# A change to a kernel

A Trainium2 kernel in raw Bass. Each change is traced through the code before it is run; then its result is given, and at the end why.

## The inputs

From the reference program:

~~~python
D_MODEL = 1024
BATCH = 1
SEQ = 256
DEPTH = 1
N_HEADS = 8
HEAD_DIM = 64
ATTN_WIDTH = N_HEADS * HEAD_DIM
KV_RANK = 128
IDX_HEADS = 8
IDX_DIM = 64
TOPK_MAX = 256
Q_BLOCK = 128
CHUNK = 128
GMLP_GROUPS = 4
GMLP_GROUP_DIM = 128
GMLP_WIDTH = GMLP_GROUPS * GMLP_GROUP_DIM
NUM_BUCKETS = 32
MAX_DISTANCE = 128
N_GROUPS = 4
EXPERTS_PER_GROUP = 8
N_EXPERTS = N_GROUPS * EXPERTS_PER_GROUP
TOP_K_INNER = 2
D_FF_EXPERT = 256
EPS = 1e-6
IN_SIZES = (ATTN_WIDTH, KV_RANK, IDX_HEADS * IDX_DIM, IDX_DIM, IDX_HEADS, GMLP_WIDTH, GMLP_WIDTH, D_MODEL, D_MODEL)
IN_COLS = ATTN_WIDTH + KV_RANK + IDX_HEADS * IDX_DIM + IDX_DIM + IDX_HEADS + 2 * GMLP_WIDTH + 2 * D_MODEL
DEPTH_2 = 2
D_RG = D_MODEL
RG_HEADS = 8
RG_HEAD_DIM = D_RG // RG_HEADS
D_ML = D_MODEL
ML_HEADS = 4
ML_HEAD_DIM = D_ML // ML_HEADS
D_MIX = D_RG + D_ML
D_IN = 2 * D_RG + 3 * D_ML
CONV_WIDTH = 4
RG_C = 8.0
ML_CHUNK = 128
_drawn_inputs = setup_inputs
def setup_inputs(seed=0):
    out = dict(first_inputs(seed))
    for name, value in second_inputs(seed + 1).items():
        if name != "x":
            out[name + "_2"] = value
    return out
def setup_inputs(seed=0):
    import zlib
    import numpy as np
    out = dict(_drawn_inputs(seed))
    spreads = {}
    factors = {'kv_norm_g': 4.859,
     'ln_v_g': 8.0,
     'ln_v_b': 8.0,
     'b_spatial': 8.0,
     'norm2_g': 3.461,
     'router_group_b': 3.947,
     'router_expert_b': 3.647,
     'final_norm_g': 5.505,
     'norm_g_2': 8.0,
     'rg_conv_b_2': 6.334,
     'rg_w_a_2': 3.06,
     'rg_b_a_2': 8.0,
     'rg_b_x_2': 8.0,
     'ml_conv_b_2': 8.0,
     'ml_w_if_2': 8.0,
     'ml_norm_g_2': 8.0,
     'final_g_2': 2.854}
    for name, (base, spread) in spreads.items():
        noise = np.random.default_rng([zlib.crc32(name.encode()), seed]).standard_normal(out[name].shape)
        drawn = base * np.exp(spread * noise) if base else spread * noise
        out[name] = __import__('jax').numpy.asarray(drawn.astype(out[name].dtype))
    for name, factor in factors.items():
        out[name] = (out[name] * factor).astype(out[name].dtype)
    return out
~~~

## The kernel

This version passes the check below. Parts that the changes do not touch are left out, as marked.

~~~python
from contextlib import ExitStack
import numpy as np
import concourse.bass as bass
from concourse import mybir
F32 = mybir.dt.float32
ALU = mybir.AluOpType
ACT = mybir.ActivationFunctionType
AX = mybir.AxisListType
P = 128
T = 256
TT = T // P
D = 1024
KB = D // P
HEADS, HD = 8, 64
RANK = 128
TOPK = min(256, T // 4)
BUCKETS = 32
GROUPS, GDIM = 4, 128
EG, EPG = 4, 8
EXPERTS = EG * EPG
FF = 256
EPS = 1e-6
LAYERS = 2
MLH, MLD = 4, 256
TAPS = 4
PAD = TAPS - 1
XW = T + 4
VW = MLD + 1
CW = 256
RING = 6
BIG = 1e30
MASKED, TAKEN = -1e38, -3e38
SCALE = HD ** -0.5
IDX_SCALE = (8 ** -0.5) * (64 ** -0.5)
C_Q, C_CKV, C_QI, C_KI, C_WI, C_U, C_V, C_GA, C_GB = 0, 512, 640, 1152, 1216, 1224, 1736, 2248, 3272
V_NORM, V_ADA, V_RCW, V_MCW, V_RCB, V_BA, V_BX, V_LAM = 0, 8, 32, 64, 96, 104, 112, 120
LOG1P = [1.0 / k for k in (17, 15, 13, 11, 9, 7, 5, 3)]
class Banks:
    def __init__(self, banks, done, free):
        self.banks, self.done, self.free = banks, done, free
        self.put, self.got, self.names = 0, 0, {}
    def acquire(self, pe, name=None):
        n = self.put
        self.put += 1
        self.names[name] = n + 1
        if n >= len(self.banks):
            pe.wait_ge(self.free, n + 1 - len(self.banks))
        return self.banks[n % len(self.banks)]
    def take(self, eng):
        n = self.got
        self.got += 1
        eng.wait_ge(self.done, n + 1)
        return self.banks[n % len(self.banks)]
    def upto(self, name):
        return self.names[name]
class Chain:
    def __init__(self, eng, sem):
        self.eng, self.sem, self.count = eng, sem, {}
    def __call__(self, ins, sem=None):
        sem = sem or self.sem
        n = self.count.get(sem.name, 0) + 1
        self.count[sem.name] = n
        ins.then_inc(sem, 1)
        self.eng.wait_ge(sem, n)
def build(nc, a, out):
    with ExitStack() as ctx:
        def sb(name, shape):
            return ctx.enter_context(nc.sbuf_tensor(name, shape, F32))
        def sem(name):
            return ctx.enter_context(nc.semaphore(name))
        psum = [ctx.enter_context(nc.psum_tensor(f"bank{i}", [P, 512], F32)) for i in range(8)]
        ring = [sb(f"ring{i}", [P, KB * CW]) for i in range(RING)]
        x = sb("x", [P, TT, D])
        hT = sb("hT", [P, KB, T])
        tmp = sb("tmp", [P, 2048])
        rxp = sb("rxp", [P, KB * XW])
        mxp = sb("mxp", [P, KB * XW])
        s0, s1, s2, s3, s4 = (sb(f"s{i}", [P, MLH * 2 * VW]) for i in range(5))
        z0, z1, s5, s6, s7 = (sb(n, [P, 2048]) for n in ("z0", "z1", "s5", "s6", "s7"))
# ... lines 80 to 82 left out
        oth_t = sb("oth", [P, 2048])
# ... lines 84 to 90 left out
        colA = sb("colA", [P, 32])
# ... lines 92 to 95 left out
        small = sb("small", [P, 64])
# ... lines 97 to 109 left out
        comb = sb("comb", [P, TT, EXPERTS])
        rt = sb("rt", [P, 128])
        desc = sb("desc", [P, EPG])
        m8 = sb("m8", [P, 8])
        lneg, labs, lsp, ly, lt = (lam[:, i, :, :] for i in range(5))
        squares = s7[:, :].rearrange("p (t d) -> p t d", t=TT)
        xn = tmp[:, :].rearrange("p (t d) -> p t d", t=TT)
        qT = s0[:, 0:1024].rearrange("p (b t) -> p b t", b=4)
# ... lines 118 to 153 left out
        heT = s5[:, 0:1024].rearrange("p (e b t) -> p e b t", e=2, b=2)
        thg = s5[:, 1024:2048].rearrange("p (e n) -> p e n", e=2)
        sg = s6[:, 0:512]
        gfin = gateB
        rxv = rxp[:, :].rearrange("p (b t) -> p b t", b=KB)
        mxv = mxp[:, :].rearrange("p (b t) -> p b t", b=KB)
        def v8(s):
            return s[:, 0:2048].rearrange("p (b t) -> p b t", b=KB)
# ... lines 162 to 179 left out
        relscr = nc.dram_tensor("rel_scratch", (HEADS, 512), F32)
        relscr_ap = relscr.ap() if hasattr(relscr, "ap") else relscr
        diag = bass.AP(relscr_ap.tensor, 0, [[1, P], [512, HEADS], [1, T]])
        def bcast(ap, n):
            return bass.AP(ap.tensor, ap.offset, [[0, P], [1, n]])
        A = Banks(psum[0:4], sem("a_done"), sem("a_free"))
        B = Banks(psum[4:8], sem("b_done"), sem("b_free"))
        slot_full = [sem(f"slot_full{i}") for i in range(RING)]
        chunk_used = sem("chunk_used")
        s_act, s_dve, s_pool = sem("act_step"), sem("dve_step"), sem("pool_step")
        S = {n: sem(n) for n in (
# ... lines 191 to 196 left out
            "rg_root", "mconv_ready", "mtanh_ready", "mc_ready", "pads_ready", "lf_wanted", "lf_ready",
            "row_wanted", "row_ready", "kw_ready", "hh_ready", "hq_ready", "y_ready",
            "adab_loaded", "layer_done", "sp_wanted", "sp_ready", "csil_wanted", "csil_tanh", "hT_ready", "ln_loaded",
            "z_used", "rg_done", "oth_ready", "ckv_ready", "rstd_used", "hb_ready")}
        def cols_of(w, c, n=CW):
            return w[:, c:c + n].rearrange("(k p) c -> p k c", p=P)
        w_in = a["w_in"][0]
        chunks = []
        def add(*parts):
            chunks.append(parts)
        full = lambda t: t[:, :].rearrange("p (k c) -> p k c", k=KB)
        def colpart(lo, n):
            return lambda t: full(t)[:, :, lo:lo + n]
# ... lines 210 to 226 left out
        def addt(*parts):
            tail.append(parts)
# ... lines 229 to 247 left out
        E0 = NB1
        L0 = NB1 + 3 * EXPERTS
        block = ctx.enter_context(nc.Block())
        nparts = [len(c) for c in chunks] + [1] * (3 * EXPERTS) + [len(c) for c in tail]
        fill_value, filled = [], [0] * RING
# ... lines 253 to 257 left out
        def _(pe):
            state = {"n": 0, "free": 0}
            def chunk(k=None):
                n = state["n"]
                state["n"] += 1
                pe.wait_ge(slot_full[n % RING], fill_value[n])
                return ring[n % RING]
            def tr(dst, src, k=P):
                return pe.transpose(dst, src, ident[0:k, 0:k])
            def transpose_x(ready, tag):
                pe.wait_ge(S["xn_ready"], ready)
                for kb in range(KB):
                    b = B.acquire(pe, f"hT{tag}{kb}")
                    for tt in range(TT):
                        m = tr(b[:, tt * P:(tt + 1) * P], xn[:, tt, kb * P:(kb + 1) * P])
                    m.then_inc(B.done, 1)
            def projT(w, m, rhs, pool, name=None, nk=KB, k0=0):
                b = pool.acquire(pe, name)
                for kb in range(nk):
                    mm = pe.matmul(b[:, 0:T], w[:, (k0 + kb) * CW + m * P:(k0 + kb) * CW + (m + 1) * P], rhs[:, kb, :],
                                   start=(kb == 0), stop=(kb == nk - 1))
                mm.then_inc(pool.done, 1)
                return mm
            def used(pool=A, mm=None):
                if mm is None:
                    chunk_free.append((pool.done, pool.put))
                else:
                    state["free"] += 1
                    mm.then_inc(chunk_used, 1)
                    chunk_free.append((chunk_used, state["free"]))
# ... lines 288 to 366 left out
            def gate_job():
                if not gate_jobs:
                    return
                j, m = gate_jobs.pop(0)
                if m == 0:
                    gst["w"] = chunk()
                projT(gst["w"], m, hT, A, f"g{2 * j + m}")
                if m == 1:
                    used()
            for h in range(HEADS + 1):
                gate_job()
                if h < HEADS:
                    o = (h % 2) * 64
                    for tt in range(TT):
# ... lines 381 to 385 left out
                        pe.matmul(b[:, 0:ns], qT[o:o + 64, h // 2, tt * P:(tt + 1) * P], kvT[o:o + 64, h // 2, 0:ns],
                                  start=False, stop=True).then_inc(B.done, 1)
                gate_job()
                if h >= 1:
# ... lines 390 to 395 left out
                    tr(b[:, P:2 * P], pn[1][:, 0:P])
                    tr(b[:, 2 * P:3 * P], pn[1][:, P:2 * P]).then_inc(A.done, 1)
                    pe.wait_ge(A.free, A.upto(f"pT{g}"))
                    b = A.acquire(pe, f"o{g}")
# ... lines 400 to 437 left out
            NR = EG + EXPERTS
# ... lines 439 to 441 left out
                              start=(kb == 0), stop=False)
                mm = pe.matmul(b[:, tt * NR:(tt + 1) * NR], ones[0:1, :], rt_b[0:1, :], start=False, stop=True)
            mm.then_inc(B.done, 1)
            pe.wait_ge(B.free, B.upto("router"))
            pe.wait_ge(A.free, A.put)
            def gate_up(e, par, wg, wu):
                if not isinstance(e, int) or e >= 2:
                    pe.wait_ge(S["he_ready"], e - 1)
                for w, bank, done in ((wg, psum[par], S["gate_done"]), (wu, psum[2 + par], S["gu_done"])):
                    pe.wait_ge(slot_full[w[0]], w[1])
                    wt = ring[w[0]]
                    for m in range(2):
                        for kb in range(KB):
                            mm = pe.matmul(bank[:, m * T:(m + 1) * T], wt[:, kb * CW + m * P:kb * CW + (m + 1) * P],
                                           hT[:, kb, :], start=(kb == 0), stop=(kb == KB - 1))
                    mm.then_inc(done, 1)
            def down(e, par, wd):
                pe.wait_ge(S["he_ready"], e + 1)
                if not isinstance(e, int) or e >= 1:
                    pe.wait_ge(S["down_out"], e * 4)
                pe.wait_ge(slot_full[wd[0]], wd[1])
                wt = ring[wd[0]][:, :].rearrange("p (k c) -> p k c", k=2)
                for tt in range(TT):
                    for hf in range(2):
                        for k in range(2):
                            mm = pe.matmul(psum[4 + 2 * tt + hf][:, :], heT[:, par, k, tt * P:(tt + 1) * P],
                                           wt[:, k, hf * 512:(hf + 1) * 512], start=(k == 0), stop=(k == 1))
                        mm.then_inc(S["down_done"], 1)
            def at(n):
                return n % RING, fill_value[n]
            def at_i(n0, i):
                return n0 % RING, i * 16 + fill_value[n0]
            gate_up(0, 0, at(E0), at(E0 + 1))
            with pe.Fori(0, (EXPERTS - 2) // 2) as i:
                for j in range(2):
                    n0 = E0 + 2 + 3 * j
                    gate_up(i * 2 + (j + 1), (j + 1) % 2, at_i(n0, i), at_i(n0 + 1, i))
                    down(i * 2 + j, j, at_i(n0 + 2, i))
            n0 = E0 + 2 + 3 * (EXPERTS - 2)
            gate_up(EXPERTS - 1, 1, at(n0), at(n0 + 1))
            down(EXPERTS - 2, 0, at(n0 + 2))
            down(EXPERTS - 1, 1, at(n0 + 3))
            state["n"] = L0
            G, U, Dn = (lambda e: (S["gate_done"], e + 1)), (lambda e: (S["gu_done"], e + 1)), \
                (lambda e: (S["down_done"], 4 * e + 4))
# ... lines 487 to 490 left out
            assert len(chunk_free) == L0
            pe.wait_ge(S["down_out"], 4 * EXPERTS)
            for l in range(LAYERS):
                pe.wait_ge(S["csil_ready"], 1)
# ... lines 495 to 508 left out
                for j in range(4):
# ... lines 510 to 513 left out
                    pe.matmul(b[:, 0:CW], ones[0:1, :], adab[0:1, j * CW:(j + 1) * CW], start=False,
                              stop=True).then_inc(A.done, 1)
                    used()
                transpose_x(3 + l, f"L{l}")
# ... lines 518 to 524 left out
                for h in range(KB):
                    pe.wait_ge(S["conv_ready"], l * KB + h + 1)
                    b = A.acquire(pe, f"ri{l}{h}")
                    pe.matmul(b[:, 0:T], w[:, h, 0:P], rxc[:, h, :], start=True, stop=True)
                    pe.matmul(b[:, T:2 * T], w[:, h, P:2 * P], rxc[:, h, :], start=True, stop=True).then_inc(A.done, 1)
                used()
                for name in ("rz", "mx"):
# ... lines 532 to 538 left out
                def headT(w, src, name):
                    for h in range(MLH):
                        b = A.acquire(pe, f"{name}{l}{h}")
                        for m in range(2):
                            for k in range(2):
                                mm = pe.matmul(b[:, m * T:(m + 1) * T], w[:, 2 * h + k, m * P:(m + 1) * P],
                                               src(2 * h + k), start=(k == 0), stop=(k == 1))
                        mm.then_inc(A.done, 1)
# ... lines 547 to 661 left out
            def load(n, parts):
                if n >= RING:
                    sp.wait_ge(*chunk_free[n - RING])
                for dst, src in parts:
                    sp.dma_start(dst(ring[n % RING]), src).then_inc(slot_full[n % RING], 16)
            for n, parts in enumerate(chunks):
                load(n, parts)
            def expert_part(e, kind):
                k = 2 if kind == "w_down" else KB
                return (lambda t: t[:, :].rearrange("p (k c) -> p k c", k=k),
                        a[kind][0, e].rearrange("(k p) c -> p k c", p=P))
# ... lines 673 to 702 left out
        def _(act):
            step = Chain(act, s_act)
            f = act.activation
            def roots(n, view):
                act.wait_ge(S["root_wanted"], n)
                step(f(view, view, ACT.Sqrt), S["root_ready"])
            def sumsq():
                for tt in range(TT):
                    step(f(squares[:, tt, :], x[:, tt, :], ACT.Square, accum_out=small[:, tt:tt + 1]), S["ssq_ready"])
            def out_copy(dst, n, func=ACT.Copy, **k):
                b = A.take(act)
                step(f(dst, b[:, 0:n], func, **k), A.free)
            act.wait_ge(S["x_loaded"], 32)
            sumsq()
            roots(1, small[:, 2:4])
            act.wait_ge(B.free, B.upto("colA"))
            step(f(csil[:, :], colA[:, 17:25], ACT.Tanh, scale=0.5), S["csil_tanh"])
            for tt in range(TT):
# ... lines 721 to 751 left out
            def gate_job():
                if gates:
                    t, m = gates.pop(0)
                    out_copy(t[:, m, :], T, ACT.Tanh, scale=0.5)
# ... lines 756 to 783 left out
                        step(f(rt[:, 12:16], src, ACT.Exp, accum_out=rt[:, 7:8]), S["exp_ready"])
                    else:
                        step(f(rt[:, 24:32], src, ACT.Exp), S["exp_ready"])
            def gate_tanh(e, par):
                act.wait_ge(S["gu_done"], e + 1)
                if isinstance(e, int) and e < 2:
                    pass
                else:
                    act.wait_ge(S["he_ready"], e - 1)
                f(thg[:, par, :], psum[par][:, :], ACT.Tanh, scale=0.5).then_inc(S["tanh_gate"], 1)
            gate_tanh(0, 0)
            gate_tanh(1, 1)
            with act.Fori(1, EXPERTS // 2) as i:
                for j in range(2):
                    gate_tanh(i * 2 + j, j)
            act.wait_ge(S["down_out"], 4 * EXPERTS)
            sumsq()
            roots(5, small[:, 2:4])
# ... lines 802 to 825 left out
                def silu_part(dst, th_dst, name):
                    for m in range(KB):
                        b = A.take(act)
                        step(f(dst[:, m, :], b[:, 0:T], ACT.Copy))
                        step(f(th_dst[:, m, :], b[:, 0:T], ACT.Tanh, scale=0.5), A.free)
# ... lines 831 to 904 left out
        def _(v):
            step = Chain(v, s_dve)
            tsc, stt, tten = v.tensor_scalar, v.scalar_tensor_tensor, v.tensor_tensor
            roots_n = {"n": 0, "ssq": 0}
            def rstd(dst, src, scale):
                roots_n["n"] += 1
                step(tsc(dst, src, scale, EPS, ALU.mult, ALU.add), S["root_wanted"])
                v.wait_ge(S["root_ready"], roots_n["n"])
                step(v.reciprocal(dst, dst))
            def norm_x(out_view):
                roots_n["ssq"] += 2
                v.wait_ge(S["ssq_ready"], roots_n["ssq"])
                rstd(small[:, 2:4], small[:, 0:2], 1.0 / D)
            def take_hT(scale, shift=None):
                for kb in range(KB):
                    b = B.take(v)
                    if shift is None:
                        step(tsc(hT[:, kb, :], b[:, 0:T], scale[:, kb:kb + 1], None, ALU.mult), B.free)
                    else:
                        step(tsc(hT[:, kb, :], b[:, 0:T], scale[:, kb:kb + 1], shift[:, kb:kb + 1], ALU.mult, ALU.add),
                             B.free)
            def log1p(dst, e, y, t):
                step(tsc(t, e, 2.0, None, ALU.add))
                step(v.reciprocal(t, t))
                step(tten(y, e, t, ALU.mult))
                step(tten(t, y, y, ALU.mult))
                step(tsc(dst, t, LOG1P[0], None, ALU.mult))
                for c in LOG1P[1:]:
                    step(stt(dst, dst, c, t, ALU.add, ALU.mult))
                step(stt(dst, dst, 1.0, y, ALU.add, ALU.mult))
                step(tsc(dst, dst, 2.0, None, ALU.mult))
            norm_x(None)
            for tt in range(TT):
                ins = tsc(xn[:, tt, :], x[:, tt, :], small[:, 2 + tt:3 + tt], None, ALU.mult)
                step(ins, S["xn_ready"]) if tt == 1 else step(ins)
# ... lines 940 to 1019 left out
                    b = B.take(v)
                    xs = x[:, tt, j * CW:(j + 1) * CW]
                    step(stt(xs, b[:, 0:CW], 0.5, xs, ALU.mult, ALU.add), B.free)
            norm_x(None)
            for tt in range(TT):
                ins = tsc(xn[:, tt, :], x[:, tt, :], small[:, 2 + tt:3 + tt], None, ALU.mult)
                step(ins, S["xn_ready"]) if tt == 1 else step(ins)
            take_hT(colA[:, 8:16])
            b = B.take(v)
            NR = EG + EXPERTS
            step(v.tensor_copy(logit[:, :, :], b[:, 0:TT * NR].rearrange("p (t n) -> p t n", t=TT)), B.free)
            v.wait_ge(S["const_ready"], 1)
            def first_max(onehot, vals, n, t1):
                step(v.tensor_reduce(t1, vals, AX.X, ALU.max))
                step(stt(onehot, vals, t1, desc[:, 0:n], ALU.is_equal, ALU.mult))
                step(v.tensor_reduce(t1, onehot, AX.X, ALU.max))
                step(tsc(onehot, desc[:, 0:n], t1, None, ALU.is_equal))
# ... lines 1037 to 1060 left out
                step(tsc(rt[:, 48:56], rt[:, 48:56], rt[:, 35:36], None, ALU.mult))
                for g in range(EG):
                    step(tsc(comb[:, tt, g * EPG:(g + 1) * EPG], rt[:, 48:56], rt[:, 36 + g:37 + g], None, ALU.mult))
            def gu(e, par):
                v.wait_ge(S["tanh_gate"], e + 1)
                v.scalar_tensor_tensor(sg[:, :], thg[:, par, :], 1.0, psum[par][:, :], ALU.add, ALU.mult) \
                    .then_inc(S["silu_ready"], 1)
                v.wait_ge(S["silu_ready"], e + 1)
                v.tensor_tensor(heT[:, par, :, :], psum[2 + par][:, :].rearrange("p (b t) -> p b t", b=2),
                                sg[:, :].rearrange("p (b t) -> p b t", b=2), ALU.mult).then_inc(S["he_ready"], 1)
                v.wait_ge(S["he_ready"], e + 1)
            def down_add(e):
                for tt in range(TT):
                    for hf in range(2):
                        k = 2 * tt + hf
                        v.wait_ge(S["down_done"], e * 4 + (k + 1))
                        if k == 0:
                            v.wait_ge(S["down_out"], e * 4)
                        xs = x[:, tt, hf * 512:(hf + 1) * 512]
                        v.scalar_tensor_tensor(xs, psum[4 + k][:, :], comb[:, tt, bass.ds(e, 1)] if not isinstance(e, int)
                                               else comb[:, tt, e:e + 1], xs, ALU.mult, ALU.add) \
                            .then_inc(S["down_out"], 1)
            gu(0, 0)
            with v.Fori(0, (EXPERTS - 2) // 2) as i:
                for j in range(2):
                    gu(i * 2 + (j + 1), (j + 1) % 2)
                    down_add(i * 2 + j)
            gu(EXPERTS - 1, 1)
            down_add(EXPERTS - 2)
            down_add(EXPERTS - 1)
            v.wait_ge(S["down_out"], 4 * EXPERTS)
            norm_x(None)
            v.wait_ge(S["gfin_loaded"], 16)
            for tt in range(TT):
                ins = stt(x[:, tt, :], x[:, tt, :], small[:, 2 + tt:3 + tt], gfin[:, :], ALU.mult, ALU.mult)
# ... lines 1096 to 1104 left out
            step(tsc(hb[:, :, :], colL[:, :, V_BA:V_BA + 2 * KB], 0.5, None, ALU.mult), S["hb_ready"])
            for l in range(LAYERS):
                step(v.tensor_copy(cBC[:, :, :], csil[:, :].unsqueeze(2).broadcast_to([P, KB, P])), S["cbc_ready"])
                norm_x(None)
                for tt in range(TT):
                    ins = tsc(xn[:, tt, :], x[:, tt, :], small[:, 2 + tt:3 + tt], None, ALU.mult)
                    step(ins, S["xn_ready"]) if tt == 1 else step(ins)
# ... lines 1112 to 1117 left out
                def conv(dst, src, wcol, bcol, m, signal):
                    step(tsc(dst[:, m, :], src[:, m, 0:T], wcol(0, m), bcol(m), ALU.mult, ALU.add))
                    for j in range(1, TAPS):
                        ins = stt(dst[:, m, :], src[:, m, j:j + T], wcol(j, m), dst[:, m, :], ALU.mult, ALU.add)
                        step(ins, signal) if j == TAPS - 1 else step(ins)
# ... lines 1123 to 1211 left out
                        xs = x[:, tt, j * CW:(j + 1) * CW]
                        ins = tten(xs, xs, hn[:, 0:CW], ALU.add)
                        step(ins, S["layer_done"]) if (j, tt) == (3, 1) else step(ins)
            norm_x(None)
            v.wait_ge(S["gfin_loaded"], 32)
            for tt in range(TT):
                step(stt(xn[:, tt, :], x[:, tt, :], small[:, 2 + tt:3 + tt], gfin[:, :], ALU.mult, ALU.mult),
                     S["layer_done"])
        @block.gpsimd
        def _(g):
# ... lines 1222 to 1229 left out
            step(g.affine_select(out=later[:, :], in_=later[:, :], compare_op=ALU.is_ge, fill=-BIG, base=0,
                                 pattern=[[1, P]], channel_multiplier=-1))
            step(g.memset(ones[:, :], 1.0))
            step(g.memset(onesr[:, :], 1.0))
            step(g.memset(sel4[:, :, :], 0.0))
            step(g.affine_select(out=sel4[:, :, :], in_=sel4[:, :, :], compare_op=ALU.not_equal, fill=1.0, base=0,
                                 pattern=[[-1, MLH], [0, P]], channel_multiplier=1))
            for k in range(EPG):
                step(g.memset(desc[:, k:k + 1], float(EPG - k)), S["const_ready"] if k == EPG - 1 else None)
            def vec(dst, name, src, s):
                g.dma_start(dst, src).then_inc(s, 16)
# ... lines 1241 to 1256 left out
                    vec(rowsL[row:row + src.shape[0], l, :], "", src, s)
                vec(rowsM[0:8, l, :], "", r8(a["ml_conv_b_2"][l]), s)
                vec(rowsM[8:16, l, :], "", r8(a["ml_norm_g_2"][l]), s)
            s = S["small_loaded"]
            NR = EG + EXPERTS
            g.dma_start(wi_w[:, :, :], cols_of(w_in, C_WI, 8)).then_inc(s, 16)
            g.dma_start(rt_w[:, :, 0:EG], cols_of(a["router_group_w"][0], 0, EG)).then_inc(s, 16)
# ... lines 1264 to 1269 left out
            g.dma_start(lng, bcast(a["ln_v_g"][0], 512)) \
                .then_inc(S["ln_loaded"], 16)
            g.dma_start(lnb, bcast(a["ln_v_b"][0], 512)).then_inc(S["ln_loaded"], 16)
            g.dma_start(bsp[0:1, :], a["b_spatial"].rearrange("a g i -> a (g i)")).then_inc(S["ln_loaded"], 16)
            g.wait_ge(B.free, B.upto("relrow"))
# ... lines 1275 to 1296 left out
            g.wait_ge(S["vln_ready"], 1)
            g.dma_start(gfin[:, :], bcast(a["final_norm_g"], D)).then_inc(S["gfin_loaded"], 16)
            g.wait_ge(S["rstd_used"], 1)
            step(g.memset(rxp[:, :], 0.0))
# ... lines 1301 to 1306 left out
            g.wait_ge(S["layer_done"], LAYERS)
            g.dma_start(gfin[:, :], bcast(a["final_g_2"], D)).then_inc(S["gfin_loaded"], 16)
def bucket_of_distance():
    n = np.maximum(T - 1 - np.arange(512), 0)
    exact = BUCKETS // 2
    nf = np.maximum(n, 1).astype(np.float32)
    large = exact + (np.log(nf / np.float32(exact)) / np.float32(np.log(128 / exact))
                     * np.float32(BUCKETS - exact)).astype(np.int32)
    bucket = np.where(n < exact, n, np.minimum(large, BUCKETS - 1))
    return (np.arange(BUCKETS)[:, None] == bucket[None, :]).astype(np.float32)
def kernel(**inputs):
# ... lines 1318 to 1321 left out
    for name, value in list(inputs.items()) + [("bucket_of_distance", bucket_of_distance())]:
        value = np.ascontiguousarray(value)
        arrays[f"in_{name}"] = value
        args[name] = nc.dram_tensor(f"in_{name}", value.shape, mybir.dt.from_np(value.dtype), kind="ExternalInput").ap()
    out = nc.dram_tensor("out", (1, T, D), F32, kind="ExternalOutput").ap()
# ... lines 1327 to 1330 left out
~~~

## The check

Each version is built for the chip and then run in the instruction-level simulator with its race detector on. The run must end, and the outputs must be finite and agree with the reference within bounds. A version can fail by a data race, a semaphore race, a deadlock, NaN or inf, wrong values, a read of memory that it has not written, or a refusal by the build. The simulator fills memory that was never written with NaN and refuses most reads of bytes that still belong to an earlier tile.

## Change 1, to the kernel above

~~~diff
--- before.py
+++ after.py
@@ -28,6 +28,8 @@
 VW = MLD + 1
 CW = 256
 RING = 6
+SLOTS = 64
+PAIRS = EXPERTS // 2
 BIG = 1e30
 MASKED, TAKEN = -1e38, -3e38
 SCALE = HD ** -0.5
@@ -111,6 +113,7 @@
         rt = sb("rt", [P, 128])
         desc = sb("desc", [P, EPG])
         m8 = sb("m8", [P, 8])
+        most = ctx.enter_context(nc.sbuf_tensor("most", [P, 1], mybir.dt.int32))
         lneg, labs, lsp, ly, lt = (lam[:, i, :, :] for i in range(5))
         squares = s7[:, :].rearrange("p (t d) -> p t d", t=TT)
         xn = tmp[:, :].rearrange("p (t d) -> p t d", t=TT)
@@ -154,6 +157,18 @@
         heT = s5[:, 0:1024].rearrange("p (e b t) -> p e b t", e=2, b=2)
         thg = s5[:, 1024:2048].rearrange("p (e n) -> p e n", e=2)
         sg = s6[:, 0:512]
+        xg = xn
+        hgT = z0[:, :].rearrange("p (q b s) -> p q b s", q=2, b=KB)
+        ye = z1[:, :].rearrange("p (q d) -> p q d", q=2)
+        combT = s7[:, 0:512].rearrange("p (q t) -> p q t", q=2)
+        pick = mxp[:, 512:1024].rearrange("p (q t s) -> p q t s", q=2, t=TT)
+        pickw = mxp[:, 1024:1536].rearrange("p (q t s) -> p q t s", q=2, t=TT)
+        slotno = mxp[:, 1536:1536 + SLOTS]
+        upto = rxp[:, 512:512 + P]
+        allone = rxp[:, 640:640 + P]
+        key = rxp[:, 768:768 + TT * EXPERTS].rearrange("p (t e) -> p t e", t=TT)
+        member = rxp[:, 832:832 + TT * EXPERTS].rearrange("p (t e) -> p t e", t=TT)
+        norm2 = oth_t[:, 1024:2048]
         gfin = gateB
         rxv = rxp[:, :].rearrange("p (b t) -> p b t", b=KB)
         mxv = mxp[:, :].rearrange("p (b t) -> p b t", b=KB)
@@ -197,6 +212,8 @@
             "rg_root", "mconv_ready", "mtanh_ready", "mc_ready", "pads_ready", "lf_wanted", "lf_ready",
             "row_wanted", "row_ready", "kw_ready", "hh_ready", "hq_ready", "y_ready",
             "adab_loaded", "layer_done", "sp_wanted", "sp_ready", "csil_wanted", "csil_tanh", "hT_ready", "ln_loaded",
+            "norm2_loaded", "routed", "most_ready", "slots_ready", "gather_done", "gather_ready", "combT_done",
+            "combT_ready", "ye_ready", "mixed",
             "z_used", "rg_done", "oth_ready", "ckv_ready", "rstd_used", "hb_ready")}
         def cols_of(w, c, n=CW):
             return w[:, c:c + n].rearrange("(k p) c -> p k c", p=P)
@@ -442,8 +459,18 @@
                               start=(kb == 0), stop=False)
                 mm = pe.matmul(b[:, tt * NR:(tt + 1) * NR], ones[0:1, :], rt_b[0:1, :], start=False, stop=True)
             mm.then_inc(B.done, 1)
-            pe.wait_ge(B.free, B.upto("router"))
+            pe.wait_ge(S["routed"], TT)
+            b = B.acquire(pe, "rank")
+            pe.matmul(b[:, 0:EXPERTS], upto, member[:, 0, :], start=True, stop=True)
+            pe.matmul(b[:, EXPERTS:2 * EXPERTS], upto, member[:, 1, :], start=True, stop=False)
+            pe.matmul(b[:, EXPERTS:2 * EXPERTS], allone, member[:, 0, :], start=False, stop=True)
+            for tt in range(TT):
+                pe.matmul(b[:, 2 * EXPERTS:3 * EXPERTS], allone, member[:, tt, :], start=(tt == 0), stop=(tt == 1))
+            pe.matmul(b[:, 3 * EXPERTS:3 * EXPERTS + SLOTS], allone, upto[:, 0:SLOTS], start=True, stop=True) \
+                .then_inc(B.done, 1)
             pe.wait_ge(A.free, A.put)
+            pe.wait_ge(S["most_ready"], 1)
+            fullest = pe.value_load(most[0:1, 0:1], min_val=0, max_val=T)
             def gate_up(e, par, wg, wu):
                 if not isinstance(e, int) or e >= 2:
                     pe.wait_ge(S["he_ready"], e - 1)
@@ -471,16 +498,98 @@
                 return n % RING, fill_value[n]
             def at_i(n0, i):
                 return n0 % RING, i * 16 + fill_value[n0]
-            gate_up(0, 0, at(E0), at(E0 + 1))
-            with pe.Fori(0, (EXPERTS - 2) // 2) as i:
-                for j in range(2):
-                    n0 = E0 + 2 + 3 * j
-                    gate_up(i * 2 + (j + 1), (j + 1) % 2, at_i(n0, i), at_i(n0 + 1, i))
-                    down(i * 2 + j, j, at_i(n0 + 2, i))
-            n0 = E0 + 2 + 3 * (EXPERTS - 2)
-            gate_up(EXPERTS - 1, 1, at(n0), at(n0 + 1))
-            down(EXPERTS - 2, 0, at(n0 + 2))
-            down(EXPERTS - 1, 1, at(n0 + 3))
+            def gather(p, q):
+                pe.wait_ge(S["slots_ready"], p * 8 + 8)
+                for hf in range(2):
+                    if not isinstance(p, int) or p >= 1:
+                        pe.wait_ge(S["gather_ready"], p * 2 - 1 + hf)
+                    for kb in range(4):
+                        for tt in range(TT):
+                            c = (4 * hf + kb) * P
+                            mm = pe.matmul(psum[hf][:, kb * P:(kb + 1) * P], xg[:, tt, c:c + P], pick[:, q, tt, :],
+                                           start=(tt == 0), stop=(tt == TT - 1))
+                    mm.then_inc(S["gather_done"], 1)
+                if not isinstance(p, int) or p >= 2:
+                    pe.wait_ge(S["down_out"], p * 8 - 8)
+                for tt in range(TT):
+                    mm = tr(psum[2][:, tt * P:(tt + 1) * P], pickw[:, q, tt, :])
+                mm.then_inc(S["combT_done"], 1)
+            def gate_up_own(e, p, q, par, wg, wu):
+                if par == 0:
+                    pe.wait_ge(S["gather_ready"], p * 2 + 2)
+                if not isinstance(e, int) or e >= 2:
+                    pe.wait_ge(S["he_ready"], e - 1)
+                for c, w, done in ((0, wg, S["gate_done"]), (2 * SLOTS, wu, S["gu_done"])):
+                    pe.wait_ge(slot_full[w[0]], w[1])
+                    wt = ring[w[0]]
+                    for m in range(2):
+                        for kb in range(KB):
+                            mm = pe.matmul(psum[3 + par][:, c + m * SLOTS:c + (m + 1) * SLOTS],
+                                           wt[:, kb * CW + m * P:kb * CW + (m + 1) * P],
+                                           hgT[:, q, kb, par * SLOTS:(par + 1) * SLOTS],
+                                           start=(kb == 0), stop=(kb == KB - 1))
+                    mm.then_inc(done, 1)
+            def down_own(e, p, par, wd):
+                pe.wait_ge(S["he_ready"], e + 1)
+                if par == 0 and (not isinstance(p, int) or p >= 1):
+                    pe.wait_ge(S["ye_ready"], p * 2)
+                pe.wait_ge(slot_full[wd[0]], wd[1])
+                wt = ring[wd[0]][:, :].rearrange("p (k c) -> p k c", k=2)
+                for hf in range(2):
+                    for k in range(2):
+                        mm = pe.matmul(psum[5 + hf][par * SLOTS:(par + 1) * SLOTS, :], heT[:, par, k, 0:SLOTS],
+                                       wt[:, k, hf * 512:(hf + 1) * 512], start=(k == 0), stop=(k == 1))
+                    mm.then_inc(S["down_done"], 2)
+            def mix(p, q, last=False):
+                pe.wait_ge(S["ye_ready"], p * 2 + 2)
+                pe.wait_ge(S["combT_ready"], p + (1 if last else 2))
+                for r in range(4):
+                    if not isinstance(p, int) or 4 * p + r >= 2:
+                        pe.wait_ge(S["down_out"], p * 8 + (2 * r - 2))
+                    pe.matmul(psum[(7, 2)[r % 2]][:, :], combT[:, q, (r // 2) * P:(r // 2 + 1) * P],
+                              ye[:, q, (r % 2) * 512:(r % 2 + 1) * 512], start=True, stop=True) \
+                        .then_inc(S["mixed"], 1)
+            def of_pair(p, n0):
+                assert RING == 6
+                return n0 % RING, p * 16 + fill_value[n0]
+            def pair(p, q):
+                n0 = E0 + 2
+                gate_up_own(p * 2 + 1, p, q, 1, of_pair(p, n0), of_pair(p, n0 + 1))
+                if not isinstance(p, int) or p >= 1:
+                    mix(p - 1, 1 - q)
+                gather(p + 1, 1 - q)
+                down_own(p * 2, p, 0, of_pair(p, n0 + 2))
+                gate_up_own(p * 2 + 2, p + 1, 1 - q, 0, of_pair(p, n0 + 3), of_pair(p, n0 + 4))
+                down_own(p * 2 + 1, p, 1, of_pair(p, n0 + 5))
+            with pe.If(fullest < SLOTS + 1):
+                gather(0, 0)
+                gate_up_own(0, 0, 0, 0, at(E0), at(E0 + 1))
+                for p in range(3):
+                    pair(p, p % 2)
+                with pe.Fori(1, (PAIRS - 2) // 2) as i:
+                    for j in range(2):
+                        pair(i * 2 + (j + 1), (j + 1) % 2)
+                n0 = L0 - 4
+                gate_up_own(EXPERTS - 1, PAIRS - 1, 1, 1, at(n0), at(n0 + 1))
+                mix(PAIRS - 2, 0)
+                down_own(EXPERTS - 2, PAIRS - 1, 0, at(n0 + 2))
+                down_own(EXPERTS - 1, PAIRS - 1, 1, at(n0 + 3))
+                mix(PAIRS - 1, 1, last=True)
+            with pe.Else():
+                gate_up(0, 0, at(E0), at(E0 + 1))
+                for e in range(2):
+                    n = E0 + 2 + 3 * e
+                    gate_up(e + 1, (e + 1) % 2, at(n), at(n + 1))
+                    down(e, e, at(n + 2))
+                with pe.Fori(1, (EXPERTS - 2) // 2) as i:
+                    for j in range(2):
+                        n0 = E0 + 2 + 3 * j
+                        gate_up(i * 2 + (j + 1), (j + 1) % 2, at_i(n0, i), at_i(n0 + 1, i))
+                        down(i * 2 + j, j, at_i(n0 + 2, i))
+                n0 = E0 + 2 + 3 * (EXPERTS - 2)
+                gate_up(EXPERTS - 1, 1, at(n0), at(n0 + 1))
+                down(EXPERTS - 2, 0, at(n0 + 2))
+                down(EXPERTS - 1, 1, at(n0 + 3))
             state["n"] = L0
             G, U, Dn = (lambda e: (S["gate_done"], e + 1)), (lambda e: (S["gu_done"], e + 1)), \
                 (lambda e: (S["down_done"], 4 * e + 4))
@@ -784,6 +893,36 @@
                         step(f(rt[:, 12:16], src, ACT.Exp, accum_out=rt[:, 7:8]), S["exp_ready"])
                     else:
                         step(f(rt[:, 24:32], src, ACT.Exp), S["exp_ready"])
+            act.wait_ge(S["most_ready"], 1)
+            fullest = act.value_load(most[0:1, 0:1], min_val=0, max_val=T)
+            def gathered(p, q):
+                if not isinstance(p, int) or p >= 2:
+                    act.wait_ge(S["gu_done"], p * 2 - 2)
+                for hf in range(2):
+                    act.wait_ge(S["gather_done"], p * 2 + (hf + 1))
+                    f(hgT[:, q, 4 * hf:4 * hf + 4, :], psum[hf][:, :].rearrange("p (b s) -> p b s", b=4), ACT.Copy) \
+                        .then_inc(S["gather_ready"], 1)
+                if not isinstance(p, int) or p >= 2:
+                    act.wait_ge(S["mixed"], p * 4 - 4)
+                act.wait_ge(S["combT_done"], p + 1)
+                f(combT[:, q, :], psum[2][:, 0:T], ACT.Copy).then_inc(S["combT_ready"], 1)
+            def tanh_own(e, par):
+                act.wait_ge(S["gu_done"], e + 1)
+                if not isinstance(e, int) or e >= 2:
+                    act.wait_ge(S["he_ready"], e - 1)
+                f(thg[:, par, 0:2 * SLOTS], psum[3 + par][:, 0:2 * SLOTS], ACT.Tanh, scale=0.5) \
+                    .then_inc(S["tanh_gate"], 1)
+            def outputs(p, q):
+                if not isinstance(p, int) or p >= 2:
+                    act.wait_ge(S["mixed"], p * 4 - 4)
+                act.wait_ge(S["down_done"], p * 8 + 8)
+                for hf in range(2):
+                    f(ye[:, q, hf * 512:(hf + 1) * 512], psum[5 + hf][:, :], ACT.Copy).then_inc(S["ye_ready"], 1)
+            def pair(p, q):
+                tanh_own(p * 2 + 1, 1)
+                gathered(p + 1, 1 - q)
+                tanh_own(p * 2 + 2, 0)
+                outputs(p, q)
             def gate_tanh(e, par):
                 act.wait_ge(S["gu_done"], e + 1)
                 if isinstance(e, int) and e < 2:
@@ -791,11 +930,22 @@
                 else:
                     act.wait_ge(S["he_ready"], e - 1)
                 f(thg[:, par, :], psum[par][:, :], ACT.Tanh, scale=0.5).then_inc(S["tanh_gate"], 1)
-            gate_tanh(0, 0)
-            gate_tanh(1, 1)
-            with act.Fori(1, EXPERTS // 2) as i:
-                for j in range(2):
-                    gate_tanh(i * 2 + j, j)
+            with act.If(fullest < SLOTS + 1):
+                gathered(0, 0)
+                tanh_own(0, 0)
+                for p in range(3):
+                    pair(p, p % 2)
+                with act.Fori(1, (PAIRS - 2) // 2) as i:
+                    for j in range(2):
+                        pair(i * 2 + (j + 1), (j + 1) % 2)
+                tanh_own(EXPERTS - 1, 1)
+                outputs(PAIRS - 1, 1)
+            with act.Else():
+                gate_tanh(0, 0)
+                gate_tanh(1, 1)
+                with act.Fori(1, EXPERTS // 2) as i:
+                    for j in range(2):
+                        gate_tanh(i * 2 + j, j)
             act.wait_ge(S["down_out"], 4 * EXPERTS)
             sumsq()
             roots(5, small[:, 2:4])
@@ -911,7 +1061,7 @@
                 step(tsc(dst, src, scale, EPS, ALU.mult, ALU.add), S["root_wanted"])
                 v.wait_ge(S["root_ready"], roots_n["n"])
                 step(v.reciprocal(dst, dst))
-            def norm_x(out_view):
+            def norm_x():
                 roots_n["ssq"] += 2
                 v.wait_ge(S["ssq_ready"], roots_n["ssq"])
                 rstd(small[:, 2:4], small[:, 0:2], 1.0 / D)
@@ -933,7 +1083,7 @@
                     step(stt(dst, dst, c, t, ALU.add, ALU.mult))
                 step(stt(dst, dst, 1.0, y, ALU.add, ALU.mult))
                 step(tsc(dst, dst, 2.0, None, ALU.mult))
-            norm_x(None)
+            norm_x()
             for tt in range(TT):
                 ins = tsc(xn[:, tt, :], x[:, tt, :], small[:, 2 + tt:3 + tt], None, ALU.mult)
                 step(ins, S["xn_ready"]) if tt == 1 else step(ins)
@@ -1020,11 +1170,14 @@
                     b = B.take(v)
                     xs = x[:, tt, j * CW:(j + 1) * CW]
                     step(stt(xs, b[:, 0:CW], 0.5, xs, ALU.mult, ALU.add), B.free)
-            norm_x(None)
-            for tt in range(TT):
-                ins = tsc(xn[:, tt, :], x[:, tt, :], small[:, 2 + tt:3 + tt], None, ALU.mult)
+            norm_x()
+            v.wait_ge(S["norm2_loaded"], 16)
+            for tt in range(TT):
+                ins = stt(xg[:, tt, :], x[:, tt, :], small[:, 2 + tt:3 + tt], norm2, ALU.mult, ALU.mult)
                 step(ins, S["xn_ready"]) if tt == 1 else step(ins)
-            take_hT(colA[:, 8:16])
+            for kb in range(KB):
+                b = B.take(v)
+                step(v.tensor_copy(hT[:, kb, :], b[:, 0:T]), B.free)
             b = B.take(v)
             NR = EG + EXPERTS
             step(v.tensor_copy(logit[:, :, :], b[:, 0:TT * NR].rearrange("p (t n) -> p t n", t=TT)), B.free)
@@ -1061,6 +1214,49 @@
                 step(tsc(rt[:, 48:56], rt[:, 48:56], rt[:, 35:36], None, ALU.mult))
                 for g in range(EG):
                     step(tsc(comb[:, tt, g * EPG:(g + 1) * EPG], rt[:, 48:56], rt[:, 36 + g:37 + g], None, ALU.mult))
+                step(tsc(member[:, tt, :], comb[:, tt, :], 0.0, None, ALU.is_gt), S["routed"])
+            b = B.take(v)
+            step(tten(key[:, :, :], b[:, 0:2 * EXPERTS].rearrange("p (t e) -> p t e", t=TT), member[:, :, :],
+                      ALU.mult))
+            step(v.tensor_copy(slotno, b[:, 3 * EXPERTS:3 * EXPERTS + SLOTS]))
+            step(v.tensor_reduce(rt[:, 0:1], b[:, 2 * EXPERTS:3 * EXPERTS], AX.X, ALU.max), B.free)
+            step(v.tensor_copy(most[:, :], rt[:, 0:1]), S["most_ready"])
+            fullest = v.value_load(most[0:1, 0:1], min_val=0, max_val=T)
+            def slots(p, q):
+                if not isinstance(p, int) or p >= 2:
+                    v.wait_ge(S["combT_done"], p - 1)
+                for tt in range(TT):
+                    for j in range(2):
+                        e = p * 2 + j
+                        es = slice(e, e + 1) if isinstance(e, int) else bass.ds(e, 1)
+                        js = slice(j * SLOTS, (j + 1) * SLOTS)
+                        tsc(pick[:, q, tt, js], slotno, key[:, tt, es], None, ALU.is_equal) \
+                            .then_inc(S["slots_ready"], 1)
+                        tsc(pickw[:, q, tt, js], slotno, key[:, tt, es], comb[:, tt, es], ALU.is_equal, ALU.mult) \
+                            .then_inc(S["slots_ready"], 1)
+            def gu_own(e, par):
+                v.wait_ge(S["tanh_gate"], e + 1)
+                n = 2 * SLOTS
+                stt(sg[:, 0:n], thg[:, par, 0:n], 1.0, psum[3 + par][:, 0:n], ALU.add, ALU.mult) \
+                    .then_inc(S["silu_ready"], 1)
+                v.wait_ge(S["silu_ready"], e + 1)
+                tten(heT[:, par, :, 0:SLOTS], psum[3 + par][:, n:2 * n].rearrange("p (b t) -> p b t", b=2),
+                     sg[:, 0:n].rearrange("p (b t) -> p b t", b=2), ALU.mult).then_inc(S["he_ready"], 1)
+                v.wait_ge(S["he_ready"], e + 1)
+            def mix_add(p):
+                for r in range(4):
+                    v.wait_ge(S["mixed"], p * 4 + (r + 1))
+                    if r == 0 and not (isinstance(p, int) and p == 0):
+                        v.wait_ge(S["down_out"], p * 8)
+                    xs = x[:, r // 2, (r % 2) * 512:(r % 2 + 1) * 512]
+                    tten(xs, psum[(7, 2)[r % 2]][:, :], xs, ALU.add).then_inc(S["down_out"], 2)
+            def pair(p, q):
+                gu_own(p * 2 + 1, 1)
+                if not isinstance(p, int) or p >= 1:
+                    mix_add(p - 1)
+                if not isinstance(p, int) or p + 2 < PAIRS:
+                    slots(p + 2, q)
+                gu_own(p * 2 + 2, 0)
             def gu(e, par):
                 v.wait_ge(S["tanh_gate"], e + 1)
                 v.scalar_tensor_tensor(sg[:, :], thg[:, par, :], 1.0, psum[par][:, :], ALU.add, ALU.mult) \
@@ -1074,22 +1270,40 @@
                     for hf in range(2):
                         k = 2 * tt + hf
                         v.wait_ge(S["down_done"], e * 4 + (k + 1))
-                        if k == 0:
+                        if k == 0 and not (isinstance(e, int) and e == 0):
                             v.wait_ge(S["down_out"], e * 4)
                         xs = x[:, tt, hf * 512:(hf + 1) * 512]
                         v.scalar_tensor_tensor(xs, psum[4 + k][:, :], comb[:, tt, bass.ds(e, 1)] if not isinstance(e, int)
                                                else comb[:, tt, e:e + 1], xs, ALU.mult, ALU.add) \
                             .then_inc(S["down_out"], 1)
-            gu(0, 0)
-            with v.Fori(0, (EXPERTS - 2) // 2) as i:
-                for j in range(2):
-                    gu(i * 2 + (j + 1), (j + 1) % 2)
-                    down_add(i * 2 + j)
-            gu(EXPERTS - 1, 1)
-            down_add(EXPERTS - 2)
-            down_add(EXPERTS - 1)
+            with v.If(fullest < SLOTS + 1):
+                slots(0, 0)
+                slots(1, 1)
+                gu_own(0, 0)
+                for p in range(3):
+                    pair(p, p % 2)
+                with v.Fori(1, (PAIRS - 4) // 2) as i:
+                    for j in range(2):
+                        pair(i * 2 + (j + 1), (j + 1) % 2)
+                for p in range(PAIRS - 3, PAIRS - 1):
+                    pair(p, p % 2)
+                gu_own(EXPERTS - 1, 1)
+                mix_add(PAIRS - 2)
+                mix_add(PAIRS - 1)
+            with v.Else():
+                gu(0, 0)
+                for e in range(2):
+                    gu(e + 1, (e + 1) % 2)
+                    down_add(e)
+                with v.Fori(1, (EXPERTS - 2) // 2) as i:
+                    for j in range(2):
+                        gu(i * 2 + (j + 1), (j + 1) % 2)
+                        down_add(i * 2 + j)
+                gu(EXPERTS - 1, 1)
+                down_add(EXPERTS - 2)
+                down_add(EXPERTS - 1)
             v.wait_ge(S["down_out"], 4 * EXPERTS)
-            norm_x(None)
+            norm_x()
             v.wait_ge(S["gfin_loaded"], 16)
             for tt in range(TT):
                 ins = stt(x[:, tt, :], x[:, tt, :], small[:, 2 + tt:3 + tt], gfin[:, :], ALU.mult, ALU.mult)
@@ -1105,7 +1319,7 @@
             step(tsc(hb[:, :, :], colL[:, :, V_BA:V_BA + 2 * KB], 0.5, None, ALU.mult), S["hb_ready"])
             for l in range(LAYERS):
                 step(v.tensor_copy(cBC[:, :, :], csil[:, :].unsqueeze(2).broadcast_to([P, KB, P])), S["cbc_ready"])
-                norm_x(None)
+                norm_x()
                 for tt in range(TT):
                     ins = tsc(xn[:, tt, :], x[:, tt, :], small[:, 2 + tt:3 + tt], None, ALU.mult)
                     step(ins, S["xn_ready"]) if tt == 1 else step(ins)
@@ -1212,7 +1426,7 @@
                         xs = x[:, tt, j * CW:(j + 1) * CW]
                         ins = tten(xs, xs, hn[:, 0:CW], ALU.add)
                         step(ins, S["layer_done"]) if (j, tt) == (3, 1) else step(ins)
-            norm_x(None)
+            norm_x()
             v.wait_ge(S["gfin_loaded"], 32)
             for tt in range(TT):
                 step(stt(xn[:, tt, :], x[:, tt, :], small[:, 2 + tt:3 + tt], gfin[:, :], ALU.mult, ALU.mult),
@@ -1230,6 +1444,10 @@
             step(g.affine_select(out=later[:, :], in_=later[:, :], compare_op=ALU.is_ge, fill=-BIG, base=0,
                                  pattern=[[1, P]], channel_multiplier=-1))
             step(g.memset(ones[:, :], 1.0))
+            step(g.memset(allone, 1.0))
+            step(g.memset(upto, 1.0))
+            step(g.affine_select(out=upto, in_=upto, compare_op=ALU.is_ge, fill=0.0, base=0, pattern=[[1, P]],
+                                 channel_multiplier=-1))
             step(g.memset(onesr[:, :], 1.0))
             step(g.memset(sel4[:, :, :], 0.0))
             step(g.affine_select(out=sel4[:, :, :], in_=sel4[:, :, :], compare_op=ALU.not_equal, fill=1.0, base=0,
@@ -1257,6 +1475,7 @@
                     vec(rowsL[row:row + src.shape[0], l, :], "", src, s)
                 vec(rowsM[0:8, l, :], "", r8(a["ml_conv_b_2"][l]), s)
                 vec(rowsM[8:16, l, :], "", r8(a["ml_norm_g_2"][l]), s)
+            g.dma_start(norm2, bcast(a["norm2_g"][0], D)).then_inc(S["norm2_loaded"], 16)
             s = S["small_loaded"]
             NR = EG + EXPERTS
             g.dma_start(wi_w[:, :, :], cols_of(w_in, C_WI, 8)).then_inc(s, 16)
~~~

### Trace

1. Hunks in order.
   - Constants `SLOTS`=64 and `PAIRS`=16, and an int32 tile `most`.
   - New views on `tmp`, z0, z1, s7, mxp[512:1600], rxp[512:896] and oth[1024:2048].
   - Ten new semaphores.
   - PE: the router wait becomes `routed`, a `rank` bank in B and `value_load`. An If/Else holds the pair pipeline on banks 0–7 or the old loop with its first trip peeled.
   - ACT: `gathered`, `tanh_own` and `outputs`, also under If/Else.
   - DVE: `norm_x()` loses its argument. `xg` carries norm2, hT becomes a plain copy, and `member`, key, slotno, slots, `gu_own` and `mix_add` are added.
   - GpSimd: memsets of `allone` and `upto`, and the norm2 DMA.

2. Rank arithmetic. `affine_select` keeps 1 where column − partition ≥ 0, so `upto[p,t]` is 1 for p ≤ t. The product with `member` is an inclusive rank from 1. The second token block adds `allone` × member[0]. `slotno` is the column sum of `upto[:, 0:64]`, which is 1..64. `key` is rank × member, so a non-member has 0 and matches no slot. The numbers agree.

3. Do the groups in one bank destroy each other? Each `start=True` group ends before the next starts, on disjoint columns. The Trainium skill's PSUM page says the first matmul's flag clears bits and not data, so finished columns survive.

4. Removed wait `pe.wait_ge(B.free, B.upto("router"))`. DVE copies the router bank with `B.free` before it computes `comb`, and `routed` follows. The rank bank is freed before `most_ready`, which PE awaits before the branch. `pe.wait_ge(A.free, A.put)` stays. All eight banks are free at entry.

5. Views inside PE operands. `xg[:, tt, c:c+P]` is 128×128 and `pick[:, q, tt, :]` is 128×128. Four kb blocks fill 512 columns of `psum[hf]`, and two halves give eight blocks. The gate bank takes 4×64 = 256 columns. Down writes partitions par·64 to par·64+63, starts 0 and 64, with M=64. The transpose of `pickw` gives slots by tokens, the stationary form that `mix` needs. Shapes close.

6. First trips. DVE runs slots(0) and slots(1): 2·2·2 = 8 increments each, so `slots_ready` is 16. PE gather(0) waits 8. ACT `gathered(0)` raises `gather_ready` to 2, and gate_up_own(0) waits 2. In pair 0, gather(1) waits `slots_ready` 16 and `gather_ready` 1 and 2. `down_own(0)` waits `he_ready` 1. After both experts `down_done` is 8, which `outputs(0)` awaits.

7. Middle trip p=5.
   - `mix(4)` waits `ye_ready` 10 and `combT_ready` 6; pair 5 is copied by then. Its r=0 waits `down_out` 38, which is 32 plus three adds of 2.
   - gather(6) waits `down_out` 40, so bank 2 is drained of mix(4) before the transposes write it.
   - `gathered(6)` waits `gu_done` 10, so experts 8 and 9 have left hgT[0], and `mixed` 20, so combT[0] has no reader.
   - slots(7) waits `combT_done` 6, after pair 5's last read of that parity.
   - Every overwrite has its wait.

8. Can this order deadlock? DVE does gu(11), mix_add(4), slots(7), gu(12). PE issues gate 11 and mix 4 first, and gather 6 needs only slots(6), written one pair earlier. ACT's `gathered(6)` needs mix(4), already issued on PE, and `outputs(5)` comes after tanh(12). No cycle.

9. Last trip. PE and ACT loops take i=1..6, p=3..14. DVE takes i=1..5, p=3..12, then 13 and 14, where `p + 2 < PAIRS` drops slots(16). The final mix waits `combT_ready` 16, exactly `PAIRS`. `down_out` ends at 16·8 = 128 = `4 * EXPERTS`; `gate_done` and `gu_done` reach 32.

10. Loader totals. `down_own` adds 2 per half, 4 per expert, matching `4 * e + 4`. One pair uses six chunks, so a slot rises 16 per pair, matching `p * 16 + fill_value[n0]`. In Else, starting at i=1 after two peeled experts keeps `i * 16`.

11. Bank sharing. ACT and DVE both read bank 3+par, but DVE waits `tanh_gate` and PE rewrites only after `he_ready` e−1. Banks 5 and 6 are rewritten after `ye_ready`. No two engines meet in one bank.

12. s7: ACT's squares are finished through `step` before combT is written, and the next `sumsq` follows `down_out` 128. tmp: `xg` stays live through gather(15); the later xn write follows `down_out` 128 too.

13. `norm2`: DMA, then `v.wait_ge(S["norm2_loaded"], 16)` before its read. Other uses of `oth_t`, z0 and z1 before the experts lie in lines left out.

14. rxp: GpSimd later runs `step(g.memset(rxp[:, :], 0.0))` behind `g.wait_ge(S["rstd_used"], 1)`. Does that wipe `upto` or race with `member`? Its increment is left out. The printed tail of the final norm, `ins = stt(x[:, tt, :], ...)`, has the form whose last step usually carries a signal; an increment there would follow all expert work, while one in attention would make a race. The printed lines do not decide, nor is any mxp clearing printed.

15. Forecast: the counts, banks and hand-overs close, so a pass is more likely than not. The riskiest access is `upto`/`member`/`key` in rxp against that memset, closed only if `rstd_used` follows the experts. If it does not, a data race comes first.

Verdict before the run: it passes the check (chance of passing: 62 in 100).

### Result

The version failed with a data race.

~~~text
PsumBankConflict: PSUM bank conflict (core 0): PE WRITE(bank2) and the earlier Activation READ(bank2) both use PSUM bank 2, partitions 0-31, and nothing orders them: the earlier instruction is Activation instruction #109 and engine PE is only synchronized with Activation instructions through #108.
Prior Instruction I-4732 : ACT Activation wait:S[combT_done]>=1 out=[dt.float32@s7_set:[[2048, 128], [1, 256]]] in=[dt.float32@bank2_set:[[512, 128], [1, 256]], 0, 1, 0] func=ActivationFunctionType.Copy  update:S[combT_ready]++1
Current Instruction I-979 :  PE Matmult out=[dt.float32@bank2_set:[[512, 128], [1, 128]]] in=[dt.float32@ident_set:[[128, 128], [1, 128]], dt.float32@mxp_set+1280:[[2080, 128], [1, 128]]] start_tensor_calc=True stop_tensor_calc=True is_transpose=True tile_size=(128, 128) tile_position=(0, 0) 
~~~

## Trying a fix

The message says a PE transpose with `pickw` as input (`mxp_set+1280`, parity 1) writes bank 2, unordered after Activation #109, the copy from bank 2 into `combT` that raises `combT_ready`. That copy waits `combT_done` 1, so it belongs to pair 0, and the write is `gather(1, 1)`. Before its transposes `gather` waits only under `p >= 2`. Its other waits at p=1, `slots_ready` 16 and `gather_ready` 1 and 2, cover copies issued before the `combT` copy. From p=2 on, `mix(p - 2)` has already waited `combT_ready` p, but pair 0 issues no mix. The change's guard in `gather` therefore leaves p=1 open. The repair must order these transposes after the first `combT` copy; a wait on `combT_ready` 1 there does so without delaying the gather matmuls in banks 0 and 1. No other printed bank reuse lacks its wait.

~~~diff
--- before.py
+++ after.py
@@ -512,4 +512,6 @@
                 if not isinstance(p, int) or p >= 2:
                     pe.wait_ge(S["down_out"], p * 8 - 8)
+                elif p == 1:
+                    pe.wait_ge(S["combT_ready"], 1)
                 for tt in range(TT):
                     mm = tr(psum[2][:, tt * P:(tt + 1) * P], pickw[:, q, tt, :])
~~~

The new wait orders the transposes of `gather(1, 1)` after the bank 2 read. It cannot close a cycle: the copy needs only `combT_done` 1, raised by `gather(0, 0)`. The second increment of `combT_ready` needs `combT_done` 2, which follows the wait, so no semaphore race arises. Later pairs keep their waits. The remaining risk is a second fault hidden by this stop, likeliest in rxp against the memset behind `rstd_used`, or in z0, z1 and mxp in left-out lines. Chance of passing: 77 in 100.

The patched version passed the check.

The run confirms that the wait on `combT_ready` closes the reported conflict and that no second fault follows in the simulator; the patched version was not run on a chip. The patch cures the fault and gives up only the unsafe overlap. Waiting `combT_ready` p for every p from 1 would also do. One phrase is false: "`slots_ready` 16 and `gather_ready` 1 and 2, cover copies" holds for `gather_ready`; `slots_ready` counts DVE's pick writes.

## Why change 1 failed

The deciding rule is from the Trainium skill's PSUM page: accesses by two engines to one bank and quadrant must be ordered. Before the change DVE alone read bank 2 in the expert loop, and `gate_up` waited `he_ready` e−1 before rewriting it. If the accesses overlap on a chip, PSUM_COLLISION is raised and the reader can get wrong data; pair 1's transposes could also replace pair 0's weights early. The chip's timing was not run.

The trace in hindsight. Step 11 closed with "No two engines meet in one bank" after looking at banks 3+par, 5 and 6 only; bank 2, shared by the transposes, ACT's copy and `mix`, was not checked there. Step 6 ran gather(1) but stopped at `slots_ready` and `gather_ready` and never asked which wait guards its transposes. Step 7 tested bank 2 at p=5 only, where the `p >= 2` guard is active, and generalised to "Every overwrite has its wait". Putting p=1 through the guard, beside the order of the three ACT copies in `gathered`, shows the gap.

Step 7 also miscounts: mix(4) at r=0 waits `down_out` 4·8−2 = 30, which is 24 plus three adds of 2, not 38. The conclusion for that wait still holds. Step 8's "gather 6 needs only slots(6)" leaves out its wait for `down_out` 40, which mix_add(4) raises in the same DVE trip; mix_add(4) comes before slots(7) and follows mix(4), which PE issues before gather(6), so there is still no cycle.

Step 14's possible rxp race is not shown by any run: the patched version leaves those lines alone and passed the simulator.

To carry over. When a pipelined helper skips a wait for its first trips (`p >= 2`), run each skipped trip for every PSUM bank it rewrites, and check that the waits left cover the last reader's instruction on the other engine, not an earlier one.
